# A change to a kernel

A Trainium2 kernel in raw Bass. Each change is traced through the code before it is run; then its result is given, and at the end why.

## The inputs

From the reference program:

~~~python
D_MODEL = 1024
BATCH = 1
SEQ = 256
DEPTH = 2
GRID_W = 64
CTX_LEN = 256
HEAD_DIM = 64
BLOCK = 128
WINDOW = 128
ROPE_BASE = 10000.0
NORM_EPS = 1e-6
NEG_INF = -1e30
N_BRANCH = 4
BRANCH_WIDTH = 256
RW_HEADS = 4
RW_WIDTH = RW_HEADS * HEAD_DIM
RW_DECAY_LORA = 64
RW_AAA_LORA = 64
RW_MV_LORA = 32
RW_GATE_LORA = 128
RW_GN_EPS = 64e-5
SW_HEADS = 4
SW_KV_HEADS = 2
MLA_HEADS = 4
MLA_NOPE = 64
MLA_ROPE = 32
MLA_V = 64
MLA_Q_RANK = 256
MLA_KV_RANK = 128
GA_HEADS = 4
GA_KV_HEADS = 2
D_FF = 3584
N_EXPERTS = 8
TOP_K = 2
D_FF_EXPERT = 3584
MOE_BLOCK = 128
IN_WIDTHS = (4 * RW_WIDTH,
             SW_HEADS * HEAD_DIM, SW_KV_HEADS * HEAD_DIM, SW_KV_HEADS * HEAD_DIM,
             MLA_Q_RANK, MLA_KV_RANK, MLA_ROPE,
             GA_HEADS * HEAD_DIM, GA_KV_HEADS * HEAD_DIM, GA_KV_HEADS * HEAD_DIM,
             N_BRANCH * D_MODEL)
kernel_name = 'hybrid_flow_backbone'
~~~

The reference program's inputs, by name, type and shape:

~~~text
x: float32 [1, 256, 1024]
c: float32 [1, 1024]
ctx: float32 [1, 256, 1024]
c_ctx: float32 [1024]
w_mod: float32 [2, 1024, 6144]
b_mod: float32 [2, 6144]
norm1: float32 [2, 1024]
norm2: float32 [2, 1024]
w_in: float32 [2, 1024, 6560]
w_branch: float32 [2, 4, 256, 1024]
w_out: float32 [2, 1024, 1024]
rw_mu: float32 [2, 2, 1024]
rw_w0: float32 [2, 2, 256]
rw_w1: float32 [2, 2, 256, 64]
rw_w2: float32 [2, 2, 64, 256]
rw_a0: float32 [2, 2, 256]
rw_a1: float32 [2, 2, 256, 64]
rw_a2: float32 [2, 2, 64, 256]
rw_v0: float32 [1, 256]
rw_v1: float32 [1, 256, 32]
rw_v2: float32 [1, 32, 256]
rw_g1: float32 [2, 256, 128]
rw_g2: float32 [2, 128, 256]
rw_k_k: float32 [2, 256]
rw_k_a: float32 [2, 256]
rw_r_k: float32 [2, 256]
rw_ln_w: float32 [2, 256]
rw_ln_b: float32 [2, 256]
sw_sink: float32 [2, 4]
mla_q_norm: float32 [2, 256]
mla_w_uq: float32 [2, 256, 384]
mla_kv_norm: float32 [2, 128]
mla_w_ukv: float32 [2, 128, 512]
ga_q_norm: float32 [2, 64]
ga_k_norm: float32 [2, 64]
ffn_w1: float32 [1, 1024, 3584]
ffn_w3: float32 [1, 1024, 3584]
ffn_w2: float32 [1, 3584, 1024]
moe_router: float32 [1, 1024, 8]
moe_w1: float32 [1, 8, 1024, 3584]
moe_w3: float32 [1, 8, 1024, 3584]
moe_w2: float32 [1, 8, 3584, 1024]
final_norm: float32 [1024]
~~~

## The kernel

This version passes the check below. Parts that the changes do not touch are left out, as marked.

~~~python
import numpy as np
import concourse.bass as bass
from concourse import mybir
from contextlib import ExitStack
P = 128
D = 1024
KD = D // P
CTX = 256
LAT = 256
TOK = CTX + LAT
DEPTH = 2
UW = 2048
# ... lines 13 to 21 left out
FT = FF // P
# ... lines 23 to 27 left out
MOD_UNITS = 6 * D // UC
# ... lines 29 to 58 left out
PROJ_UNITS, MERGE_UNITS, OUT_UNITS = 10, 20, 4
# ... lines 60 to 62 left out
EARLY_MODS = 2 * D // UC
EARLY_ORDER = [m for pair in range(EARLY_MODS // 2) for m in (pair, EARLY_MODS // 2 + pair)]
ATTENTION_MODS = ([(0, m) for m in range(EARLY_MODS, MOD_UNITS)] + [(1, m) for m in range(EARLY_MODS)],
                  [(1, m) for m in range(EARLY_MODS, MOD_UNITS)])
ATTENTION_IN = [EARLY_MODS + PROJ_UNITS]
ATTENTION_IN.append(ATTENTION_IN[0] + len(ATTENTION_MODS[0]) + MERGE_UNITS + OUT_UNITS + FFN_IN_UNITS + FFN_OUT_UNITS
                    + PROJ_UNITS)
MOD_AT = {(0, m): n for n, m in enumerate(EARLY_ORDER)}
for _at, _mods in zip(ATTENTION_IN, ATTENTION_MODS):
    MOD_AT.update({lm: _at + n for n, lm in enumerate(_mods)})
LAYER_UNITS = tuple([at - PROJ_UNITS + u for u in range(PROJ_UNITS)] + [at + len(mods) + u for u in range(rest)]
                    for at, mods, rest in zip(ATTENTION_IN, ATTENTION_MODS,
# ... lines 75 to 80 left out
ATT_AT, GATE_AT = 8, 2 * PROJ_UNITS
OUT_AT = GATE_AT + 2 * MERGE_UNITS
# ... lines 83 to 110 left out
        rows, cols = key
# ... lines 112 to 125 left out
def backbone(nc, wstream, small, vecs, consts, router, xin, out, known):
# ... lines 127 to 129 left out
    with ctx:
# ... lines 131 to 134 left out
        ring = sb("ring", [P, RING, UW])
# ... lines 136 to 164 left out
        bank = [ctx.enter_context(nc.psum_tensor(f"bank{i}", [P, TOK], F32)) for i in range(8)]
        unit_loaded = [sem(f"unit_loaded{i}") for i in range(RING)]
        moe_loaded = [sem(f"moe_loaded{i}") for i in range(MOE_RING)]
        unit_used = sem("unit_used")
# ... lines 169 to 176 left out
        def done(*step):
            name, value = book.known.get(step, ("products", 1))
            return by_name[name], value
# ... lines 180 to 185 left out
        def S(name, at=0, n=128):
# ... lines 187 to 194 left out
            return hats_of[d][:, 4 + q, :]
        def kh(d, q):
            return hats_of[d][:, 6 + q, :]
        def X(d, i, j):
            if d == 0:
                return T(i + j)
            at = SPARE[i] + j
            return ring[:, at // 4, at % 4 * TOK:(at % 4 + 1) * TOK]
        vt = T(VT_, 2).rearrange("p a b -> p (a b)").rearrange("p (c f) -> p c f", c=NCH)
        def whole(i):
            return T(i).rearrange("p (h t) -> p h t", h=4)
        def blocks(i):
            return T(i).rearrange("p (k h t) -> p k h t", k=2, h=4)
        DD, D2, FW = blocks(M_), blocks(M_ + 1), blocks(M_ + 2)
        FG_of = (blocks(FG_), blocks(FG_ + 1))
        EC, D8 = blocks(E0_), blocks(D8_)[:, 0]
        E1_of = (whole(E1_), whole(E1_ + 1))
        AR2_of = ((whole(AR2_), whole(AR2_ + 1)), (whole(AR2_ + 2), whole(AR2_ + 3)))
        def ends(d):
            return (rows(0), rows(1)) if d == 0 else (rows(1), rows(0))
        bk_of = (T(BK_), T(BK_ + 1))
        ORDER = {0: (0, 1, 2, 3), 1: (1, 0, 3, 2)}
        groups = [(d, c) for d in range(2) for c in ORDER[d]]
        def q_blocks(l):
            lat = [(CTX, TOK), (CTX + P, TOK)]
            return lat if l == DEPTH - 1 else lat + [(0, CTX), (P, CTX)]
# ... lines 221 to 231 stand in the diff
        norm_jobs = [("mla_q", [CQ, CQ + 1], 256), ("mla_kv", [CKV], 128), ("ga_q", [GAQ], HD), ("ga_q", [GAQ + 1], HD),
                     ("ga_k", [GAK], HD)]
        norm_bank = (6, 7, 4, 5, 6)
        def lo(l):
            return 0 if l < DEPTH - 1 else CTX
        def key_only(l, name):
            return 0 if name in ("swk", "gak", "kpe", "ga_k", "mla_kv") else lo(l)
        def acc_tokens(t):
            return Shifted(acc[:, t, :])
        def attention_products(l):
            q, a = slice(lo(l), TOK), slice(0, TOK)
            return [(CQ, P, q), (CQ + 1, P, q), (CKV, P, a), (KPE, 96, a), (GAQ, P, q), (GAQ + 1, P, q),
                    (GAK, P, a), (SWK, P, a), (SWQ, P, q), (SWQ + 1, P, q)]
        router_w = sb("router_w", [P, KD, EXPERTS])
        logit, pick1, pick2 = sb("logit", [P, 2, 8]), sb("pick1", [P, 2, 8]), sb("pick2", [P, 2, 8])
        picked = sb("picked", [P, 2, 8])
        scan8, gate8, rank8 = sb("scan8", [P, 2, 8]), sb("gate8", [P, 2, 8]), sb("rank8", [P, 2, 8])
        top = sb("top", [P, 2, 2])
        topd = sb("topd", [P, 2])
        over = sb("over", [P, 3, 8])
        over_f = sb("over_f", [P, 5])
        over_i = sb("over_i", [P, 5], I32)
        pass_rank, pass_gate = sb("pass_rank", [P, 2, PASSES + 1]), sb("pass_gate", [P, 2, PASSES + 1])
        ftm = T(0, 4).rearrange("p a b -> p (a b)").rearrange("p (t d) -> p t d", t=2)
        acc = T(4, 4).rearrange("p a b -> p (a b)").rearrange("p (k t) -> p k t", k=KD)
# ... lines 257 to 261 left out
        ring_low = part("weights_low", [P, RING, UW], ring_at)
# ... lines 263 to 266 left out
        h_low = part("h_low", [P, KD, TOK], hT_at)
        h_parts = {"rwkv": (split_tiles("h_high_rwkv", 28), split_tiles("h_low_rwkv", 36)),
                   "attention": (split_tiles("h_high_attention", 28), split_tiles("h_low_attention", 36)),
                   "gates": (split_tiles("h_high_gates", 8), h_low),
                   "ffn": (split_tiles("h_high_ffn", 30), h_low)}
# ... lines 272 to 305 left out
        def _(sp):
# ... lines 307 to 311 left out
            scratch = {units[0] + u: l for l, units in enumerate(LAYER_UNITS) for u in (5, 6, 7)}
# ... lines 313 to 330 left out
            def load(first, j, q):
                s = q % MOE_RING
                sp.wait_ge(moe_used, j * MOE_UNITS + ((EXPERTS + 1) * MOE_UNITS + q - MOE_RING + 1))
                sp.dma_start(moe_slot(s)[0], wstream[first + q]).then_inc(moe_loaded[s], 16)
# ... lines 335 to 337 left out
            first = first_unit(0)
            for q in range(AHEAD):
                load(first, 0, q)
            with sp.If(again > 0):
                with sp.Fori(0, again) as j:
                    first = first_unit(j)
                    for q in range(AHEAD, MOE_UNITS):
                        load(first, j, q)
                    first = first_unit(j + 1)
                    for q in range(AHEAD):
                        load(first, j + 1, q)
# ... lines 349 to 353 left out
        def _(pe):
            def mm(o, lhsT, rhs, first=True, last=True):
                return nc.tensor.matmul(o, lhsT, rhs, start=first, stop=last)
            def three(o, left, right, first, last):
                mm(o, left[0], right[0], first, False)
                mm(o, left[0], right[1], False, False)
                return mm(o, left[1], right[0], False, last)
            half = [0]
            def next_half():
                j = half[0]
                half[0] += 1
                u, cols = half_at(j)
                pe.wait_ge(*done("weights low", j))
                return j, wh[:, j % 4, :], ring_low[:, u % RING, cols]
            def half_done(ins, j, *step):
                u, _ = half_at(j)
                ins.then_inc(*tick(unit_used if j % 2 else products, *step))
                book.same(step, ("used", j))
            def project(o, w, stage, l, cols, width=P):
                high, low = h_parts[stage]
                for k in range(KD):
                    pe.wait_ge(*done("h low", stage, l, k))
                    left = (w[0][:, k * P:k * P + width], w[1][:, k * P:k * P + width])
                    ins = three(o, left, (high[:, k, cols], low[:, k, cols]), k == 0, k == KD - 1)
                return ins
            def mod_row(l, m, b):
                u = MOD_AT[l, m]
                pe.wait_ge(unit_loaded[u % RING], 16 * (u // RING + 1))
                w = ring[:, u % RING, :]
                for k in range(KD):
                    g = k % 4
                    ins = mm(bank[b][32 * g:32 * g + 32, 0:UC], csil[:, k, :], w[:, k * UC:(k + 1) * UC],
                             k < 4, k >= 4)
                ins.then_inc(*tick(unit_used, "mod row product", l, m))
            def mod_turn(l, m, half, b):
                pe.wait_ge(*done("mod row", l, m))
                for c in range(2):
                    at = (half * 2 + c) * P
                    ins = mm(bank[b][:, UC + 2 * c:UC + 2 * c + 2], T(ROWS)[:, at:at + P], C("sel", 2))
                ins.then_inc(*tick(products, "mod product", l, m))
            def first_modulation():
                pe.wait_ge(*done("csil rest"))
                for n in range(EARLY_MODS + 1):
                    if n < EARLY_MODS:
                        if n >= 2:
                            pe.wait_ge(*done("mod row", 0, EARLY_ORDER[n - 2]))
                        mod_row(0, EARLY_ORDER[n], n % 2)
                    if n >= 1:
                        if n >= 3:
                            pe.wait_ge(*done("mod", 0, EARLY_ORDER[n - 3]))
                        mod_turn(0, EARLY_ORDER[n - 1], (n - 1) % 2, 3 - n % 2)
# ... lines 405 to 412 left out
            def rwkv_in(l):
                for i, t in enumerate(IN_ORDER):
                    j, *w = next_half()
                    if i >= 4:
                        pe.wait_ge(*done("f0", l, IN_ORDER[i - 4]))
                    half_done(project(bank[i % 4][:], w, "rwkv", l, slice(0, TOK)), j, "f product", l, t)
# ... lines 419 to 428 left out
            def inner(l):
# ... lines 430 to 433 left out
                for n, name in enumerate(("w1", "a1", "g1") + (("v1",) if l else ())):
# ... lines 435 to 438 left out
            def direction(l, d):
                half_rows = slice(HD * d, HD * d + HD)
                for j in range(2):
                    if d == 0:
                        pe.wait_ge(*done("inner", l, "a1" if j else "w1"))
                    else:
                        pe.wait_ge(*(done("v gate", l, j) if l else done("kk root", l, j)))
# ... lines 446 to 520 left out
            def carry_across(l, m):
                first, second = ends(groups[m][0])
                pe.wait_ge(*done("W", l, m))
                for p in range(2):
                    pe.wait_ge(*done("u", l, m, p))
                    for q in range(2):
                        ins = mm(bank[6 + p][second, P + q * HD:P + (q + 1) * HD], FW[first, 1, 2 * p + q, :],
                                 uu[first, p, q, :])
# ... lines 529 to 546 left out
            def carry_y(l, m):
                d, c = groups[m]
                if c * CH >= lo(l):
# ... lines 550 to 565 left out
            def gram_blocks(l, n):
                d, c = groups[n]
                first, second = ends(d)
# ... lines 569 to 585 left out
                for q in range(2):
                    for p in range(2):
                        ins = mm(bank[2 + p][second, (4 + q) * HD:(5 + q) * HD], ar_of[d][rows(p), q, c, 0, second],
                                 bh(d, q)[rows(p), of_chunk(first)])
# ... lines 590 to 594 left out
            def across_second(l, n):
                first, second = ends(groups[n][0])
                pe.wait_ge(*done("G2", l, n))
                pe.wait_ge(*done("FC", l, n))
                across(bank[3], first, FW[:, 0], FG_of[n % 2][:, 1], second).then_inc(*tick(products, "W product", l, n))
            def solve(l, n):
                d, c = groups[n]
                first, second = ends(d)
# ... lines 603 to 675 left out
            def attention_in(l):
                outs, own_cols, lat = attention_products(l), slice(lo(l), TOK), slice(CTX, TOK)
                def product(n):
                    j, *w = next_half()
# ... lines 680 to 682 left out
                    half_done(project(bank[n % 4][:, cols], w, "attention", l, cols), j, "attention product", l, n)
# ... lines 684 to 721 left out
                def rotate(n):
# ... lines 723 to 725 left out
                    elif name in ("gaq", "gak"):
# ... lines 727 to 738 left out
                def values(b):
                    if b == 0:
                        both.extend(next_half() for _ in range(2))
# ... lines 742 to 745 left out
                    for k in range(KD):
# ... lines 747 to 749 left out
                        if b == 3 and k == 3:
                            half_done(ins, j, "values half", l)
                    if b == 1:
                        ins.then_inc(*tick(products, "values product", l, 0))
                    elif b == 3:
                        half_done(ins, j, "values product", l, 1)
# ... lines 756 to 794 left out
            def attention(l):
                pairs, mods = pairs_of(l), ATTENTION_MODS[l]
                def scores(n):
                    br, q, nk, _, hs = pairs[n]
                    if n == 0:
                        pe.wait_ge(*done("roped", l, len(rope_jobs) - 1))
                        pe.wait_ge(*done("v taken", l, 1))
                        pe.wait_ge(*done("k taken", l, 3))
                        pe.wait_ge(*done("kpe spread", l, 3))
                        pe.wait_ge(*done("values taken", l, 1))
                    if n >= 2:
                        pe.wait_ge(*done("exp", l, n - 2, 1))
                        pe.wait_ge(*done("max", l, n - 2))
                    band = br == 0 and q >= CTX
                    for a in range(0, nk, LAT):
                        masked = band and a == CTX
                        for s, h in enumerate(hs):
                            if br == 1:
                                left, right = T(QC + h)[0:96, q:q + P], T(KC + h)[0:96, a:a + LAT]
                            else:
                                tq, tk = ((SWQ, SWK), None, (GAQ, GAK))[br]
                                half_rows = slice(HD * (h // 2), HD * (h // 2) + HD)
                                left, right = T(tq + h % 2)[half_rows, q:q + P], T(tk)[half_rows, a:a + LAT]
                            ins = mm(bank[2 * (n % 2) + s][:, a:a + LAT], left, right, True, not masked)
                        if masked:
                            for s in range(2):
                                ins = mm(bank[2 * (n % 2) + s][:, a:a + LAT], C("ident"),
                                         C("band", LAT, (q - CTX) // P * LAT), False, True)
                    ins.then_inc(*tick(products, "scores", l, n))
                def head(n):
                    br, q, nk, _, hs = pairs[n]
                    for s in range(2):
                        pe.wait_ge(*done("turned", l, n, s))
                        if n:
                            pe.wait_ge(*done("head out", l, n - 1, s))
                    for b in range(nk // P):
                        for s, h in enumerate(hs):
                            if br == 1:
                                v = T(VC, 2).rearrange("p a (b f) -> p (a b) f", f=256)[:, b, h * HD:(h + 1) * HD]
                            else:
                                v = T((SWV, None, GAV)[br])[:, b * P + h // 2 * HD:b * P + h // 2 * HD + HD]
                            ins = mm(bank[6][rows(h), 0:P], v, T(PTB + s)[:, b * P:(b + 1) * P], b == 0, b == nk // P - 1)
                    ins.then_inc(*tick(products, "head", l, n))
                def turn(n):
                    for s in range(2):
                        pe.wait_ge(*done("probs", l, n, s))
                        if n:
                            pe.wait_ge(*done("turned", l, n - 1, s))
                        for b in range(pairs[n][2] // P):
# ... lines 844 to 875 stand in the diff
                        if n >= 4:
                            pe.wait_ge(*done("merged", l, n - 4))
                        j, *w = both[i % 2]
                        for k in range(2):
                            y = i // 2 * 2 + k
                            at = slice(y * P, (y + 1) * P)
                            pe.wait_ge(*done("y low", l, y))
                            ins = three(bank[4 + n % 4][:, cols], (w[0][:, at], w[1][:, at]),
                                        (y_high[y // 4][:, y % 4, cols], y_low[:, y, cols]), k == 0, k == 1)
                        if i < 6:
                            ins.then_inc(*tick(products, "branch product", l, n))
                        else:
                            half_done(ins, j, "branch product", l, n)
                for t in range(KD):
                    j, *w = next_half()
                    if t >= 4:
                        pe.wait_ge(*done("residual", l, 1, t - 4))
                    else:
                        pe.wait_ge(*done("gate", l, 31))
                    for k in range(KD):
                        at = slice(k * P, (k + 1) * P)
                        pe.wait_ge(*done("m low", l, k))
                        ins = three(bank[t % 4][:, cols], (w[0][:, at], w[1][:, at]),
                                    (m_high[:, k, cols], m_low[:, k, cols]), k == 0, k == KD - 1)
                    half_done(ins, j, "out product", l, t)
                    if t >= 1:
                        mean_square(("n2", l), cols, 4, range(t - 1, t))
                mean_square(("n2", l), cols, 4, range(KD - 1, KD))
            def dense_ffn(l):
                for p in range(PAIRS):
                    for part_ in range(2):
                        for c in range(2):
                            t = 2 * p + c
                            j, *w = next_half()
                            if t >= 4:
                                pe.wait_ge(*done("silu" if part_ == 0 else "hidden", l, t - 4))
                            ins = project(bank[4 * part_ + t % 4][:], w, "ffn", l, slice(0, TOK))
                            half_done(ins, j, "w1" if part_ == 0 else "w3", l, t)
# ... lines 914 to 917 left out
                last = range(FT - 3, FT)
                for k in range(FT - 3):
                    j, *w = next_half()
# ... lines 921 to 925 left out
                    half_done(ins, j, "down half", l, k)
                held = {}
                for t in range(KD):
                    for k in last:
                        if t == 0:
                            held[k] = next_half()
# ... lines 932 to 934 left out
                        if t == KD - 1:
                            half_done(ins, j, *(("down product", l, t) if k == FT - 1 else ("down half", l, k)))
# ... lines 937 to 980 left out
            def expert_pass(i):
                def three(o, left, cols, q, first, last):
                    high, low = moe_high(q), moe_slot(q)[1]
                    mm(o, left[0], high[:, cols], first, False)
                    mm(o, left[0], low[:, cols], False, False)
                    return mm(o, left[1], high[:, cols], False, last)
# ... lines 987 to 1001 left out
                for p in range(PAIRS):
# ... lines 1003 to 1021 left out
                    if p == 3:
                        pe.wait_ge(*in_pass(i, "gates picked"))
# ... lines 1024 to 1026 left out
                        ins.then_inc(*tick(e_products, "gates turned"))
                pe.wait_ge(*in_pass(i, "tokens picked"))
                for b in range(2):
                    pe.wait_ge(*(in_pass(i, "added", 3) if b else in_pass(i, "gates kept")))
# ... lines 1031 to 1051 left out
            pe.wait_ge(*done("first picked"))
            for b in range(2):
                gather_tokens(b).then_inc(*tick(products, "first gathered", b))
# ... lines 1055 to 1062 left out
            pe.wait_ge(*done("last kept", 0))
            pe.wait_ge(*done("last kept", 1))
            for g in range(4):
                if g >= 2:
                    pe.wait_ge(*done("last added", g - 2))
                scatter_rows(g).then_inc(*tick(products, "last scattered", g))
# ... lines 1069 to 1072 left out
        def _(act):
# ... lines 1074 to 1096 left out
            def h_high(stage, l, k, cols):
                high, _ = h_parts[stage]
                f(high[:, k, cols], hT[:, k, cols], ACT.Copy).then_inc(*tick(scalars, "h high", stage, l, k))
            def modulate(l, which, cols_of, stage=None, some=range(KD)):
                for k in some:
                    act.wait_ge(*done("x scaled", (f"n{which}", l), k))
                    act.wait_ge(*done("gains", l, which - 1, k // 2))
                    act.wait_ge(*done("mod", l, EARLY_MODS // 2 + k // 2 if which == 1 else MOD_UNITS - 1))
                    for n, (cols, s) in enumerate(cols_of):
# ... lines 1106 to 1108 left out
                    if stage and k > some[0]:
                        act.wait_ge(*done("h", l, which, k - 1))
                        h_high(stage, l, k - 1, slice(0, TOK))
                if stage:
                    act.wait_ge(*done("h", l, which, some[-1]))
                    h_high(stage, l, some[-1], slice(0, TOK))
# ... lines 1115 to 1126 left out
            def mod_row(l, m, half, b):
                act.wait_ge(*done("mod row product", l, m))
                f(T(ROWS)[:, half * UC:(half + 1) * UC], bank[b][:, 0:UC], ACT.Copy).then_inc(*tick(scalars, "mod row", l, m))
            def mod_bias(l, m, b):
                act.wait_ge(*done("mod product", l, m))
                for c in range(2):
                    ins = f(modT[:, l, 2 * m + c, :], bank[b][:, UC + 2 * c:UC + 2 * c + 2], ACT.Identity,
                            bias=V("b_mod", 48 * l + 2 * m + c))
                ins.then_inc(*tick(scalars, "mod", l, m))
            both = [(slice(0, CTX), 1), (slice(CTX, TOK), 0)]
            for n in range(EARLY_MODS + 1):
                if n < EARLY_MODS:
                    if n >= 2:
                        act.wait_ge(*done("mod product", 0, EARLY_ORDER[n - 2]))
                    mod_row(0, EARLY_ORDER[n], n % 2, n % 2)
                if n >= 1:
                    mod_bias(0, EARLY_ORDER[n - 1], 3 - n % 2)
# ... lines 1144 to 1155 left out
            for l in range(DEPTH):
# ... lines 1157 to 1162 left out
                def inner():
                    for n, (name, func, dst) in enumerate((("w1", ACT.Tanh, TH_), ("a1", ACT.Copy, AH_),
# ... lines 1165 to 1188 left out
                def gates_up():
# ... lines 1190 to 1192 left out
                    if l:
                        for j, tile in enumerate((GH_, VH_)):
                            act.wait_ge(*done("v product", l, j))
                            f(T(tile), bank[4 + j][:], ACT.Sigmoid, bias=V("v0", j)).then_inc(*tick(scalars, "v gate", l, j))
                for i, t in enumerate(IN_ORDER):
# ... lines 1198 to 1238 left out
                def across_second(n):
                    first, _ = ends(groups[n][0])
                    copy(FW[first, 1], by_head(3, 0, first), ("W", "W product"), n)
# ... lines 1242 to 1273 left out
                cols = slice(lo(l), TOK)
                act.wait_ge(*done("group end", l, 7))
                for k in range(KD):
                    h_high("attention", l, k, slice(0, TOK))
# ... lines 1278 to 1289 left out
                def taken(n):
# ... lines 1291 to 1294 left out
                    if n >= 2:
                        weights_high(at + min(ATT_AT + n + 5, GATE_AT))
                def norm_squares(n):
# ... lines 1298 to 1300 left out
                    for i, t in enumerate(tiles):
# ... lines 1302 to 1337 left out
                for i in range(2):
                    act.wait_ge(*done("values product", l, i))
                    for n, tile in enumerate((GAV, SWV)):
                        ins = f(T(tile)[:, i * UC:(i + 1) * UC].rearrange("p (b f) -> p b f", b=2),
                                bank[2 + i][:].rearrange("p (b n f) -> p n b f", b=2, n=2)[:, n], ACT.Copy)
                    ins.then_inc(*tick(scalars, "values taken", l, i))
                for i in range(2):
                    act.wait_ge(*done("v up", l, i))
                    f(T(VC + i), bank[6 + i][:], ACT.Copy).then_inc(*tick(scalars, "v taken", l, i))
                pairs, mods = pairs_of(l), ATTENTION_MODS[l]
                scale = [HD ** -0.5, 96 ** -0.5, HD ** -0.5]
                def probs(n):
                    br, q, nk, i, hs = pairs[n]
                    act.wait_ge(*done("max", l, n))
                    if n >= 2:
                        act.wait_ge(*done("probs", l, n - 2, 1))
                    if n >= 3:
                        act.wait_ge(*done("turn", l, n - 3, 1))
                    for s in range(2):
                        u = 2 * (n % 2) + s
                        if br == 0:
                            f(es[:, u:u + 1], V("sink", 4 * l + 2 * i + s), ACT.Exp, bias=nm[:, u:u + 1])
                        f(T(PB[n % 3 * 2 + s])[:, 0:nk], bank[u][:, 0:nk], ACT.Exp, scale=scale[br], bias=nm[:, u:u + 1],
                          accum_out=dn[:, u:u + 1]).then_inc(*tick(scalars, "exp", l, n, s))
                def turned(n):
                    nk = pairs[n][2]
                    for s in range(2):
                        act.wait_ge(*done("turn", l, n, s))
# ... lines 1366 to 1388 stand in the diff
                def m_part(k):
                    act.wait_ge(*done("merged", l, k // 2 * 8 + 6 + k % 2))
                    f(m_high[:, k, cols], T(MT + k)[:, cols], ACT.Copy).then_inc(*tick(scalars, "m high", l, k))
                for n in range(32):
                    act.wait_ge(*done("gate product", l, n))
# ... lines 1394 to 1401 stand in the diff
                weights_high(at + OUT_AT + 4)
                if l == 0:
                    act.dma_start(sm[:], small[1]).then_inc(small_loaded, 16)
                squares(("n2", l), cols, (l, 1), 4, at + FFN_AT, KD if l else KD // 2)
                modulate(l, 2, both if l == 0 else both[1:], "ffn" if l == 0 else None)
                if l == 0:
                    weights_high(at + FFN_AT + 4)
                    for t in range(FT):
                        act.wait_ge(*done("w1", l, t))
                        if t >= 2:
                            act.wait_ge(*done("hidden", l, t - 2))
                        f(T(28 + t % 2), bank[t % 4][:], ACT.Silu).then_inc(*tick(scalars, "silu", l, t))
                        weights_high(at + FFN_AT + t // 2 * 4 + (5 if t % 2 == 0 else 8))
                    for k in range(FT):
                        weights_high(at + DOWN_AT + k + 1)
                        act.wait_ge(*done("hidden", l, k))
                        if k >= 4:
                            act.wait_ge(*done("used", at + DOWN_AT + k - 4))
                        f(hid_high[:, k % 4, :], T(k), ACT.Copy).then_inc(*tick(scalars, "hidden high", l, k))
            for q in range(AHEAD):
                act.wait_ge(moe_loaded[q], 16)
                f(moe_high(q), moe_slot(q)[0], ACT.Copy).then_inc(*tick(scalars, "first high", q))
            for i in range(4):
                act.wait_ge(*done("tokens turned", i))
                f(ftm[:, i // 2, i % 2 * 512:i % 2 * 512 + 512], bank[2 + i][:], ACT.Copy)\
                    .then_inc(*tick(scalars, "tokens kept", i))
            act.wait_ge(*done("top two"))
            f(topd[:], topd[:], ACT.Exp).then_inc(*tick(scalars, "top exp"))
            def expert_pass(i):
# ... lines 1431 to 1445 left out
                for p in range(PAIRS):
# ... lines 1447 to 1453 left out
                    if p == 3:
                        keep(ptg, bank[0][:, 0:LAT], ("gates turned",), "gates kept")
# ... lines 1456 to 1469 left out
            for b in range(2):
                act.wait_ge(*done("first gathered", b))
                f(xh[:, 4 * b:4 * b + 4, :], bank[b][:].rearrange("p (k t) -> p k t", k=4), ACT.Copy)\
                    .then_inc(*tick(scalars, "first kept", b))
# ... lines 1474 to 1483 left out
            f(dn[:, 3:4], V("eps"), ACT.Copy).then_inc(*tick(scalars, "last kept", 0))
            squares(("final",), slice(CTX, TOK), (1, 2), 2)
        @block.vector
        def _(dve):
# ... lines 1488 to 1497 left out
            def gains(l, which, pair=None):
                first, count = (0, KD) if pair is None else (2 * pair, 2)
                dve.wait_ge(*done("mod", l, (MOD_UNITS - 1 if which else EARLY_MODS - 1) if pair is None else
                                  EARLY_MODS // 2 + pair))
                sc = modT[:, l, 24 * which + 8 + first:24 * which + 8 + first + count, :]
                g = V(("norm1", "norm2")[which], KD * l + first, count).unsqueeze(2).to_broadcast([P, count, 2])
                step(vx.scalar_tensor_tensor(gain[:, l, which, first:first + count], sc, 1.0, g, ALU.add, ALU.mult),
                     "gains", l, which, first // 2)
# ... lines 1506 to 1508 left out
            def scale_x(tag, cols, l=None, stage=None):
# ... lines 1510 to 1519 left out
                for k in range(KD + 4 if stage else KD):
                    if k >= 4 and stage:
                        if early and k in (8, 10):
                            gains(0, 0, k // 2 - 2)
                            if k == 10:
                                weights_low(1)
                        h_low(stage, l, k - 4, slice(0, TOK))
# ... lines 1527 to 1529 left out
            def weights_low(upto):
                while split[0] < upto:
                    j = split[0]
                    split[0] += 1
                    u, cols = half_at(j)
                    dve.wait_ge(*done("weights high", j))
                    step(vx.tensor_tensor(ring_low[:, u % RING, cols], ring[:, u % RING, cols],
                                          wh[:, j % 4, :].bitcast(F32), ALU.subtract), "weights low", j)
            def h_low(stage, l, k, cols):
                high, low = h_parts[stage]
                dve.wait_ge(*done("h high", stage, l, k))
                step(vx.tensor_tensor(low[:, k, cols], hT[:, k, cols], high[:, k, cols].bitcast(F32), ALU.subtract),
                     "h low", stage, l, k)
            def h_lows(stage, l, cols):
                for k in range(KD):
                    h_low(stage, l, k, cols)
# ... lines 1546 to 1549 left out
            def features(l):
                at = LAYER_START[l]
                weights_low(at + 4)
                for i, t in enumerate(IN_ORDER):
# ... lines 1554 to 1560 left out
                    weights_low(min(at + i + 5, at + ATT_AT))
# ... lines 1562 to 1598 left out
            def values(l, j):
                if l == 0:
                    step(vx.tensor_copy(vfirst[:, j, :], T(V_ + j)), "v", l, j)
                else:
                    dve.wait_ge(*done("v gate", l, j))
# ... lines 1604 to 1609 left out
            def running_sums(l, d, j):
                dve.wait_ge(*done("decay", l, d, j))
                w, s = X(d, LW_, j), X(d, Q_, j)
                chain(vx.tensor_scalar(w, w, -float(np.exp(-0.5)), None, ALU.mult))
# ... lines 1614 to 1662 left out
            def carry_state(l, m):
# ... lines 1664 to 1669 left out
                if c * CH >= lo(l):
# ... lines 1671 to 1678 left out
            def carry_y(l, m):
                d, c = groups[m]
                if c * CH >= lo(l):
# ... lines 1682 to 1730 left out
            def solve(l, n):
# ... lines 1732 to 1752 left out
                elif n < 4:
                    rates(l, 1, n - 2)
                    hats(l, 1, n - 2)
                elif n >= 6:
                    weights_low(LAYER_START[l] + ATT_AT + 2 * n - 10)
# ... lines 1758 to 1772 left out
            def head_norm(l):
                cols = slice(lo(l), TOK)
                own()
                h_lows("attention", l, slice(0, TOK))
# ... lines 1777 to 1788 left out
                weights_low(LAYER_START[l] + ATT_AT + 5)
# ... lines 1790 to 1796 left out
            def attention_prep(l):
                at, lat = LAYER_START[l] + ATT_AT, slice(CTX, TOK)
                def norm(n):
# ... lines 1800 to 1804 left out
                    for i, t in enumerate(tiles):
# ... lines 1806 to 1819 left out
                weights_low(at + 8)
                norm(0)
                norm(1)
                weights_low(at + 11)
                norm(2)
                norm(3)
                weights_low(at + 12)
# ... lines 1827 to 1833 left out
            def attention(l):
                pairs = pairs_of(l)
# ... lines 1836 to 1838 left out
                def maxima(n):
                    br, q, nk, i, hs = pairs[n]
                    dve.wait_ge(*done("scores", l, n))
                    if n >= 2:
                        dve.wait_ge(*done("exp", l, n - 2, 1))
                    for u in (2 * (n % 2), 2 * (n % 2) + 1):
                        ins = vx.reduce_max(mx[:, u:u + 1], bank[u][:, 0:nk], AX.X)
                    chain(ins)
                    if br == 0:
                        chain(vx.scalar_tensor_tensor(mx[:, both(n)], mx[:, both(n)], scale[br],
                                                      V("sink", 4 * l + 2 * i, 2), ALU.mult, ALU.max))
                    step(vx.tensor_scalar(nm[:, both(n)], mx[:, both(n)], -1.0 if br == 0 else -scale[br], None, ALU.mult),
                         "max", l, n)
                def probs(n):
                    br, q, nk, i, hs = pairs[n]
                    dve.wait_ge(*done("exp", l, n, 1))
                    if br == 0:
                        chain(vx.tensor_tensor(dn[:, both(n)], dn[:, both(n)], es[:, both(n)], ALU.add))
                    chain(vx.reciprocal(rs[:, both(n)], dn[:, both(n)]))
                    for s in range(2):
                        u, pr = 2 * (n % 2) + s, T(PB[n % 3 * 2 + s])[:, 0:nk]
                        step(vx.tensor_scalar(pr, pr, rs[:, u:u + 1], None, ALU.mult), "probs", l, n, s)
                def head_out(n):
                    br, q, nk, i, hs = pairs[n]
                    dve.wait_ge(*done("head", l, n))
                    for s, h in enumerate(hs):
                        step(vx.tensor_copy(T(2 * (br + 1) + h // 2)[rows(h), q:q + P], bank[6][rows(h), 0:P]),
                             "head out", l, n, s)
                for n in range(steps_of(l)):
                    if n < len(pairs):
                        maxima(n)
                    if 1 <= n <= len(pairs):
# ... lines 1871 to 1876 stand in the diff
                g0 = (2, 5)[which - 1] * 8 + t
                segs = [(slice(0, CTX), 1), (slice(CTX, TOK), 0)][(0 if lo(l) == 0 else 1):]
                for cols, s in segs:
                    ins = vx.scalar_tensor_tensor(xT[:, t, cols], src[:, cols], modT[:, l, g0, s:s + 1], xT[:, t, cols],
                                                  ALU.mult, ALU.add)
                step(ins, "residual", l, which, t)
# ... lines 1883 to 1891 stand in the diff
                def m_low_part(k):
                    dve.wait_ge(*done("m high", l, k))
                    step(vx.tensor_tensor(m_low[:, k, cols], T(MT + k)[:, cols], m_high[:, k, cols].bitcast(F32),
                                          ALU.subtract), "m low", l, k)
                for n in range(32):
                    cp, i, c = n // 8, n % 8 // 2, n % 2
                    if n % 8 == 0:
                        weights_low(at + GATE_AT + 10 * cp + 12)
                    dve.wait_ge(*done("branch product", l, n))
                    dve.wait_ge(*done("gate", l, n))
                    m = T(MT + 2 * cp + c)[:, cols]
                    if i == 0:
                        step(vx.tensor_tensor(m, T(SG + n % 8)[:, cols], bank[4 + n % 4][:, cols], ALU.mult),
                             "merged", l, n)
                    else:
                        chain(vx.tensor_tensor(T(MTMP)[:, cols], T(SG + n % 8)[:, cols], bank[4 + n % 4][:, cols],
                                               ALU.mult))
                        step(vx.tensor_tensor(m, m, T(MTMP)[:, cols], ALU.add), "merged", l, n)
                        own()
                    if cp == 3 and n % 8 < 6:
                        m_low_part(n % 8)
                m_low_part(6)
                m_low_part(7)
                weights_low(at + OUT_AT + 4)
                for t in range(KD):
                    dve.wait_ge(*done("out product", l, t))
                    residual(l, 1, t, bank[t % 4])
                    weights_low(min(at + OUT_AT + t + 5, at + OUT_AT + KD))
                    if l == 0 and t >= KD // 2:
                        weights_low(at + FFN_AT + t - KD // 2 + 1)
            step(vx.memset(csil[:, :, 2:32], 0.0), "csil rest")
            dve.wait_ge(vec_loaded, 16)
            for l in range(DEPTH):
# ... lines 1925 to 1935 left out
                scale_x(("n2", l), slice(lo(l), TOK), l, None if l else "ffn")
                if l == 0:
                    at = LAYER_START[l]
                    weights_low(at + FFN_AT + 4)
                    for t in range(FT):
                        if t % 2 == 0:
                            weights_low(at + FFN_AT + 2 * t + 6)
# ... lines 1943 to 1945 left out
                        weights_low(at + FFN_AT + (2 * t + 7 if t % 2 == 0 else 2 * t + 6))
                    for k in range(FT):
                        weights_low(at + DOWN_AT + k + 1)
# ... lines 1949 to 1954 left out
                    weights_low(LAYER_START[1] + 1)
# ... lines 1956 to 1959 left out
            for n, pick in enumerate((pick1, pick2)):
# ... lines 1961 to 1981 left out
            dve.wait_ge(*done("first high", 0))
# ... lines 1983 to 1987 left out
            step(pick_tokens(0), "first picked")
            for q in range(1, AHEAD):
                dve.wait_ge(*done("first high", q))
                rest(q)
            for b in range(2):
                dve.wait_ge(*done("first kept", b))
                step(vx.tensor_tensor(xl[:, 4 * b:4 * b + 4, :], bank[b][:].rearrange("p (k t) -> p k t", k=4),
                                      xh[:, 4 * b:4 * b + 4, :].bitcast(F32), ALU.subtract), "first low", b)
            own()
            dve.sem_inc(e_vectors, per_pass(e_vectors))
            dve.wait_ge(*done("top exp"))
# ... lines 1999 to 2023 left out
            def expert_pass(i):
                dve.wait_ge(*in_pass(i - 1, "gates turned"))
# ... lines 2026 to 2028 left out
                ins.then_inc(*tick(e_vectors, "gates picked"))
# ... lines 2030 to 2082 left out
            step(vx.memset(rs[:, 3:4], 0.0), "last kept", 1)
            for g in range(4):
                dve.wait_ge(*done("last scattered", g))
                step(add_rows(g), "last added", g)
# ... lines 2087 to 2096 left out
def layouts(x, ctx, c, c_ctx, w_mod, b_mod, norm1, norm2, w_in, w_branch, w_out, rw_mu, rw_w0, rw_w1, rw_w2,
# ... lines 2098 to 2129 left out
    def merge(l):
        gates = w_in[l].reshape(KD, P, -1)[:, :, 2464:]
        wb = w_branch[l].reshape(KD, P, D)
        for cp in range(4):
            for i in range(4):
                put(gates[:, :, i * D + cp * UC:i * D + (cp + 1) * UC])
            put(wb[:, :, cp * UC:(cp + 1) * UC])
# ... lines 2137 to 2147 left out
    for lm in ATTENTION_MODS[0]:
# ... lines 2149 to 2155 left out
    for lm in ATTENTION_MODS[1]:
# ... lines 2157 to 2160 left out
    for i in range(EXPERTS):
        wide = e[i, :2 * PAIRS].reshape(PAIRS, 2, P, KD // 2, 2, UC)
        for n, m in enumerate((moe_w1, moe_w3)):
# ... lines 2164 to 2261 left out
~~~

## The check

Each version is built for the chip and then run in the instruction-level simulator with its race detector on. The run must end, and the outputs must be finite and agree with the reference within bounds. A version can fail by a data race, a semaphore race, a deadlock, NaN or inf, wrong values, a read of memory that it has not written, or a refusal by the build. The simulator fills memory that was never written with NaN and refuses most reads of bytes that still belong to an earlier tile. The race detector takes semaphore waits and drains, with what follows from them, as order. Queue order serves between TensorE's matmuls and transposes, except in the row-tile case below; on another engine it does not order a compute instruction's write after an earlier compute instruction's read, whatever the distance. It also counts as data races, when nothing orders them, two engines on one PSUM bank and 32-partition quadrant, reads included; two matmuls from different row tiles of one tiling mode into one bank and quadrant; and two Pool instructions in which different Q7 cores both read or both write the same 16 partitions, the cores being counted from each operand's start partition. A wait on an engine's compute instruction covers its earlier compute instructions. Most reads of SBUF or PSUM bytes last written under another tensor's name are refused, padding included.

## Change 1, to the kernel above

~~~diff
--- before.py
+++ after.py
@@ -221,11 +221,15 @@
         def pairs_of(l):
             return [(br, q, nk, i, hs) for br in range(3) for q, nk in q_blocks(l) for i, hs in enumerate(((0, 3), (1, 2)))]
         def steps_of(l):
-            return max(len(pairs_of(l)) + 3, mod_step(l) + len(ATTENTION_MODS[l]))
-        def mod_step(l):
-            return 0 if l else 3
+            return len(pairs_of(l)) + 3
+        def mods_at(l, n):
+            twice = len(ATTENTION_MODS[l]) - len(pairs_of(l))
+            return range(2 * n, 2 * n + 2) if n < twice else range(n + twice, n + twice + 1) if n < len(pairs_of(l)) else ()
         def weights_due(l, n):
-            return GATE_AT + 2 * (n - steps_of(l) + 3)
+            return GATE_AT + 2 * (n - len(pairs_of(l)) + 2)
+        def gate_tiles_of(l, n):
+            per, first = (1, 12) if l == 0 else (2, 8)
+            return range(max(0, per * (n - first)), max(0, min(KD, per * (n - first + 1))))
         rope_jobs = [("qc", 0), ("qc", 1), ("qc", 2), ("qc", 3), ("kpe", 0), ("gaq", 0), ("gaq", 1), ("gak", 0),
                      ("swk", 0), ("swq", 0), ("swq", 1)]
         rope_tile = {"swq": SWQ, "swk": SWK, "gaq": GAQ, "gak": GAK, "qc": QC, "kpe": KPE}
@@ -844,32 +848,41 @@
                             ins = nc.tensor.transpose(bank[4 + s][:, b * P:(b + 1) * P],
                                                       T(PB[n % 3 * 2 + s])[:, b * P:(b + 1) * P], C("ident"))
                         ins.then_inc(*tick(products, "turn", l, n, s))
-                for n in range(steps_of(l)):
-                    if n < len(pairs):
-                        scores(n)
-                    m = n - mod_step(l)
-                    if 0 <= m < len(mods):
-                        if m:
-                            pe.wait_ge(*done("mod", *mods[m - 1]))
-                        mod_row(*mods[m], 7)
+                def heads_and_turns(n):
                     if 3 <= n < len(pairs) + 3:
                         head(n - 3)
                     if 2 <= n < len(pairs) + 2:
                         turn(n - 2)
-                    if 0 <= m < len(mods):
+                for n in range(steps_of(l)):
+                    if n < len(pairs):
+                        scores(n)
+                    for i, m in enumerate(mods_at(l, n)):
+                        if m:
+                            pe.wait_ge(*done("mod", *mods[m - 1]))
+                        mod_row(*mods[m], 7)
+                        if i == 0:
+                            heads_and_turns(n)
                         mod_turn(*mods[m], m % 2, 7)
+                    if n >= len(pairs):
+                        heads_and_turns(n)
+                    if len(pairs) <= n < len(pairs) + 2:
+                        gate_product(l, n - len(pairs))
+            def gate_product(l, n):
+                cols = slice(lo(l), TOK)
+                j, *w = next_half()
+                if n >= 4:
+                    pe.wait_ge(*done("gate", l, n - 4))
+                else:
+                    pe.wait_ge(*done("exp", l, len(pairs_of(l)) - 2 + n // 2, 1))
+                half_done(project(bank[n % 4][:, cols], w, "gates", l, cols), j, "gate product", l, n)
             def merge(l):
                 cols = slice(lo(l), TOK)
                 last = len(pairs_of(l)) - 1
                 for cp in range(4):
-                    for i in range(8):
-                        j, *w = next_half()
-                        n = cp * 8 + i
-                        if n >= 4:
-                            pe.wait_ge(*done("gate", l, n - 4))
-                        elif n == 0:
-                            pe.wait_ge(*done("head out", l, last, 1))
-                        half_done(project(bank[n % 4][:, cols], w, "gates", l, cols), j, "gate product", l, n)
+                    for n in range(8 * cp if cp else 2, 8 * cp + 8):
+                        gate_product(l, n)
+                    if cp == 0:
+                        pe.wait_ge(*done("head out", l, last, 1))
                     both = [next_half() for _ in range(2)]
                     for i in range(8):
                         n = cp * 8 + i
@@ -1366,23 +1379,29 @@
                         if n:
                             act.wait_ge(*done("head", l, n - 1))
                         f(T(PTB + s)[:, 0:nk], bank[4 + s][:, 0:nk], ACT.Copy).then_inc(*tick(scalars, "turned", l, n, s))
+                def row_of(m):
+                    if m >= 2:
+                        act.wait_ge(*done("mod product", *mods[m - 2]))
+                    mod_row(*mods[m], m % 2, 7)
                 for n in range(steps_of(l)):
-                    m = n - mod_step(l)
-                    if 0 <= m < len(mods):
-                        if m >= 2:
-                            act.wait_ge(*done("mod product", *mods[m - 2]))
-                        mod_row(*mods[m], m % 2, 7)
+                    if mods_at(l, n):
+                        row_of(mods_at(l, n)[0])
                     if 2 <= n < len(pairs) + 2:
                         turned(n - 2)
-                    if 0 <= m < len(mods):
-                        mod_bias(*mods[m], 7)
+                    if mods_at(l, n):
+                        mod_bias(*mods[mods_at(l, n)[0]], 7)
                     if n < len(pairs):
                         probs(n)
+                    for m in mods_at(l, n)[1:]:
+                        row_of(m)
+                        mod_bias(*mods[m], 7)
+                    for k in gate_tiles_of(l, n):
+                        if k == 0:
+                            act.wait_ge(*done("head", l, len(pairs) // 3 - 1))
+                        h_high("gates", l, k, cols)
                     if GATE_AT < weights_due(l, n):
                         weights_high(at + min(weights_due(l, n), GATE_AT + 4))
                 act.wait_ge(*done("head", l, len(pairs) - 1))
-                for k in range(KD):
-                    h_high("gates", l, k, cols)
                 def y_part(y):
                     act.wait_ge(*(done("branch a", l, y) if y < 2 else done("head out", l, len(pairs) - 1, 1)))
                     f(y_high[y // 4][:, y % 4, cols], T(y)[:, cols], ACT.Copy).then_inc(*tick(scalars, "y high", l, y))
@@ -1394,8 +1413,9 @@
                     if n >= 8:
                         act.wait_ge(*done("merged", l, n - 8))
                     f(T(SG + n % 8)[:, cols], bank[n % 4][:, cols], ACT.Sigmoid).then_inc(*tick(scalars, "gate", l, n))
-                    if n < 8:
-                        y_part(n)
+                    if n < 4:
+                        y_part(2 * n)
+                        y_part(2 * n + 1)
                     weights_high(at + GATE_AT + n // 8 * 10 + n % 8 + 5)
                 for k in range(KD):
                     m_part(k)
@@ -1871,6 +1891,8 @@
                         probs(n - 1)
                     if 3 <= n < len(pairs) + 3:
                         head_out(n - 3)
+                    for k in gate_tiles_of(l, n - 1):
+                        h_low("gates", l, k, slice(lo(l), TOK))
                     if GATE_AT < weights_due(l, n):
                         weights_low(LAYER_START[l] + min(weights_due(l, n), GATE_AT + 4))
             def residual(l, which, t, src):
@@ -1883,9 +1905,8 @@
             def merge(l):
                 cols = slice(lo(l), TOK)
                 at = LAYER_START[l]
-                h_lows("gates", l, cols)
                 for y in range(KD):
-                    weights_low(at + GATE_AT + min(y + 4, 8))
+                    weights_low(at + GATE_AT + y // 2 + 4)
                     dve.wait_ge(*done("y high", l, y))
                     step(vx.tensor_tensor(y_low[:, y, cols], T(y)[:, cols], y_high[y // 4][:, y % 4, cols].bitcast(F32),
                                           ALU.subtract), "y low", l, y)
~~~

### Trace

1. Hunks in order.
   - Helpers: `steps_of` becomes pairs+3. `mods_at` replaces `mod_step`, `weights_due` comes earlier, and `gate_tiles_of` is new.
   - PE: mod rows and turns are rescheduled on bank 7. Gate products 0 and 1 (banks 0 and 1) move into the attention steps, and the head-out wait moves after gate products 2..7.
   - ACT: `row_of` is added, the second mod of a step comes after `probs`, `h_high("gates")` moves into the steps, and `y_part` runs in pairs.
   - DVE: `h_low("gates")` moves into the steps.
   - DVE merge: `h_lows` is removed and `weights_low` goes to `y // 2 + 4`.

2. Counts. With UC=256, MOD_UNITS=24 and EARLY_MODS=8, so the mod lists hold 24 and 16. `pairs_of` gives 3·4·2=24 and 3·2·2=12.
   - Layer 0: twice=0, so m=n for n=0..23.
   - Layer 1: twice=4, so n=0..3 give 0..7 and n=4..11 give 8..15.
   - Every mod appears once and in order, and unit_used keeps the stream order. Steps are 27 and 15, enough for head(n-3).

3. Can two mods in one step lock? Layer 1, step 0.
   - PE runs scores(0), row(0), turn(0), then `wait mod mods[0]`, row(1), turn(1).
   - ACT runs row_of(0), mod_bias(0), probs(0), row_of(1), mod_bias(1). probs(0) needs max 0, which needs scores(0), already issued.
   - Step 3: PE row(6) waits on mod 5, which ACT ends in step 2 after probs(2). PE then runs head(0) and turn(1). ACT runs row_of(6), turned(1), mod_bias(6), probs(3), row 7. PE's wait for mod 6 is met before probs(3). No cycle.
   - ACT reuses a ROWS half after `done("mod product", *mods[m - 2])`.

4. Bank 7. row(m) follows `done("mod", *mods[m - 1])`, and turn(m) follows `done("mod row", ...)`. In layer 0 the first row now comes at step 0 instead of 3. It sits behind scores(0)'s waits, `v taken 1` (which reads bank 7) among them, and behind the rope, kpe and values waits. Layer 1 already began at step 0 with those waits. The prep lines for norm bank 7 are left out, but `v up` writes bank 7 and its reader is waited for.

5. Gate products 0 and 1 write banks 0 and 1. Who reads those last? Pair 22 (layer 1: pair 10) is even, so it holds banks 0 and 1. PE waits for `exp` of pair len-2, s=1. ACT's exp itself follows `max`, so the DVE reads are covered. Products 2 and 3 wait for exp of len-1 (banks 2 and 3), and n>=4 waits for gate n-4. The dropped head-out wait guarded nothing in these banks.

6. Branch products use banks 4..7 and now follow `head out last,1`, placed after `gate_product` 2..7. Bank 6 is covered there. Banks 4 and 5 are covered by `turned` before the last head. Bank 7's last mod_bias precedes ACT's y high, which `y low` implies. That closes the banks.

7. Half order. At step 24, PE takes half GATE_AT and needs it split. weights_due at 23 is +2 and at 24 is +4, on both ACT and DVE. In layer 1 these are steps 11 and 12.
   - Halves 20..23 need wh slots of halves 16..19, used in attention_in. The merge units need ring room: all mod rows are issued by step 23 (11), and ACT's call comes after its last bias. The body of `weights_high` is left out, but this order asks nothing of later PE work.

8. Gate tiles. Layer 0: ACT k=n-12 for n=12..19, DVE one step later, 13..20. Layer 1: ACT k pairs at n=8..11, DVE at 9..12. At n-1=-1 the range is (0,0), and above the last it is empty (for example range(9,8)). Each k occurs once.
   - Layer 1, step 12: PE issues head(9) and turn(10), then gate_product(0) waits for h low 7. DVE runs probs(11), head_out(9), then h_low 6 and 7, whose highs ACT made at step 11. head(9) is already issued, so nothing blocks.

9. Are the overwritten bytes free? `h_low` lies at `hT_at`, and DVE reads hT[k] and writes the same bytes in one instruction after ACT's `h high` k. The attention stage's low split tiles are 36 on, so its low part does not use hT, and no printed PE line reads hT. Other k's stay valid under hT's name because each slice is separate.

10. `h_high_gates` is built from tiles 8 on. What lives there during attention? The constants SWQ, CQ, GAQ, QC and PB are in lines left out.
    - The printed wait `done("head", l, len(pairs) // 3 - 1)` covers branch 0's last reader, pair 7 (or 3). That fits tiles holding sliding-window operands and compressed MLA projections already consumed.
    - Whether GAQ, GAK, GAV or PB fall among them cannot be read here.
    - ACT at step n has also passed scores(n), and turned(n-2) waits for head(n-3): head 9 at step 12, head 5 at layer 1's step 8.
    - Twelve projection tiles fit in 8..27, eight of them outside GA, so a safe layout is possible. No printed line contradicts it.

11. DVE merge without `h_lows`. Which wait went with it? h high 7, formerly after the last head. y_low writes now wait for `y high`, which ACT issues after `act.wait_ge(*done("head", l, len(pairs) - 1))`. That wait remains. For y>=2, y high also implies the last head out, closing the DVE read-after-write on T(y).

12. y pairing. ACT at n runs gate n, y 2n and 2n+1, then high up to +n+5. DVE at y=2 needs half +4, split by ACT at n=0. At y=6 it needs up to +6, split by n=2, before y high 6 at n=3. Then `weights_low(+12)` needs highs up to +11, which ACT reaches at n=7. That needs only gate products up to 7, which come before the head-out and branch waits. y_part(2) at n=1 waits for the last head_out at DVE step 26, fed by PE head at step 26, with gate products 0 and 1 earlier. gate_product(4) waits for gate 0, already issued. No cycle.

13. Python names: `gate_product` is defined in the PE block before any call is made, range slices and truth tests work, and `cols` exists in the ACT loop. No new operand kind appears, and tick values follow program order.

14. Weighing: no deadlock or bank conflict follows from the printed lines. The riskiest new access is ACT's early write of tiles 8..15, closed as far as visible by the branch-0 head wait and turned's head waits. The forecast is a pass, with the residual risk a data race on those tiles.

Verdict before the run: it passes the check (chance of passing: 80 in 100).

### Result

The version passed the check. It also gave the right result on a Trainium2 chip.

## Why change 1 passed

A near version failed with a data race:

~~~text
RaceCondition: Single-core race (core 0)
WRITE(ring) without proper synchronization with prior op READ(ring) which is PE instruction #8363, but this WRITE is only synchronized with PE instructions through #8362. The current op is SDMA packets on HWDGE queue of SP (qSPDynamicHW) engines 0,1,2,3,4,5,6,7,8,9,10,11,12,13,14,15 (#138 on engine 0).
Prior Instruction I-12113 :  PE Matmult wait:S[unit_loaded0]>=544 out=[dt.float32@bank7_set:[[512, 32], [1, 256]]] in=[dt.float32@ring_set:[[8192, 128], [1, 256]], dt.float32@csil_set:[[256, 128], [1, 32]]] start_tensor_calc=True stop_tensor_calc=False tile_size=(128, 32) tile_position=(0, 0) 
[cut]
~~~

From that version to this one (the hunks that bear on the fault; one other is left out):

~~~diff
--- before.py
+++ after.py
@@ -222,5 +222,8 @@
             return [(br, q, nk, i, hs) for br in range(3) for q, nk in q_blocks(l) for i, hs in enumerate(((0, 3), (1, 2)))]
         def steps_of(l):
-            return max(len(pairs_of(l)) + 3, len(ATTENTION_MODS[l]))
+            return len(pairs_of(l)) + 3
+        def mods_at(l, n):
+            twice = len(ATTENTION_MODS[l]) - len(pairs_of(l))
+            return range(2 * n, 2 * n + 2) if n < twice else range(n + twice, n + twice + 1) if n < len(pairs_of(l)) else ()
         def weights_due(l, n):
             return GATE_AT + 2 * (n - len(pairs_of(l)) + 2)
@@ -846,17 +849,21 @@
                                                       T(PB[n % 3 * 2 + s])[:, b * P:(b + 1) * P], C("ident"))
                         ins.then_inc(*tick(products, "turn", l, n, s))
-                for n in range(steps_of(l)):
-                    if n < len(pairs):
-                        scores(n)
-                    if n < len(mods):
-                        if n:
-                            pe.wait_ge(*done("mod", *mods[n - 1]))
-                        mod_row(*mods[n], 7)
+                def heads_and_turns(n):
                     if 3 <= n < len(pairs) + 3:
                         head(n - 3)
                     if 2 <= n < len(pairs) + 2:
                         turn(n - 2)
-                    if n < len(mods):
-                        mod_turn(*mods[n], n % 2, 7)
+                for n in range(steps_of(l)):
+                    if n < len(pairs):
+                        scores(n)
+                    for i, m in enumerate(mods_at(l, n)):
+                        if m:
+                            pe.wait_ge(*done("mod", *mods[m - 1]))
+                        mod_row(*mods[m], 7)
+                        if i == 0:
+                            heads_and_turns(n)
+                        mod_turn(*mods[m], m % 2, 7)
+                    if n >= len(pairs):
+                        heads_and_turns(n)
                     if len(pairs) <= n < len(pairs) + 2:
                         gate_product(l, n - len(pairs))
~~~

The weakest place is `unit_used`, one count for every ring unit. By its use, SP must reuse ring slots on totals taken in stream order; SP's ring wait itself is not printed. `mod_row` ticks it, and so does each odd half through `half_done`. The rule comes from this code: a total proves which reads ended only if PE consumes units in the order loaded.

Layer 1 has 16 mods and 12 pairs. The near version ran mod n at step n, up to step 15, while `gate_product` 0 and 1 ran at steps 12 and 13. Product 1 therefore ticked `unit_used` before mod rows 14 and 15, which precede it in the stream. Its tick stood in for row 14's, so SP could refill a slot still to be read.

The message fits. The late read is a `bank7`/`csil` matmul from `ring` with start set, PE #8363, while SP is ordered only through #8362. Likely #8363 opens mod row 14 and #8362 ends gate product 1.

Here `mods_at` gives two mods at steps 0 to 3 and one at 4 to 11. `if len(pairs) <= n < len(pairs) + 2` starts the gates at step 12, so every row ticks first. Layer 0, with 24 mods and 24 pairs, finishes at step 23.

The trace in hindsight. The forecast was right. Step 2 decided it: mods 0..15 fall in steps 0..11 of layer 1 and "unit_used keeps the stream order". Step 7 adds that all mod rows are issued by step 23 (11), ahead of the gate halves. Neither spells out that gate product 1's tick could stand in for a mod row's, and step 14 names another access as riskiest. Step 10 rested on tile constants left out and guessed a safe layout was possible; step 7 rested on the omitted body of `weights_high`; step 4 left the norm readers of bank 7 open. The pass settles these for the simulator's checks, and the chip gave the right result.

To carry over. When products are moved ahead in a loop whose reads share one consumption count, list the ticks per step and confirm that they still follow the order in which the units are loaded, above all in the layer where the two loops differ in length.
